# Transformer block with attention, pooling, gated fusion and top-two routed experts

A Trainium2 kernel in Tile, and a series of changes to it. Each change is traced through the code, then its result is given.

The kernel normalises and modulates the inputs, forms attention and pooling branches with weights split into two float32r parts, fuses them by sigmoid gates, and routes 256 tokens to two of 32 experts. Experts are handled in pairs: one-hot matmuls gather up to 64 tokens each, `gate_up`, `turn` and `down` compute the expert, and a matmul with `OT` adds the pair into four `ya` banks. Weights stream on the sync queue through seven ring pools with 20 slots in total, loaded two experts ahead, and an `If` block after expert 25 handles tokens beyond the capacity. PSUM is divided into four `acc`, two `two` and two `tmp` tiles. Data dependencies and slot releases order the engines, and `keep_in_program_order` pins the TensorE instructions of the expert phase outside the `If` block.

## The kernel

This version passes the check below.

~~~python
from contextlib import ExitStack
import concourse.bass as bass
import concourse.tile as tile
from concourse import mybir
from concourse.bass import ds
from concourse._compat import with_exitstack
F32 = mybir.dt.float32
F32R = mybir.dt.float32r
BF = mybir.dt.bfloat16
I32 = mybir.dt.int32
AF = mybir.ActivationFunctionType
OP = mybir.AluOpType
AX = mybir.AxisListType
PSUM = bass.MemoryType.PSUM
D = 1024
KD = 8
T = 256
H = 8
NE = 32
FE = 512
CAP = 64
OV = 25
EG = 2
ALPHA = 2.0 ** 0.25
EPS = 1e-5
NEG = -1e30
WINS = (2, 4, 8, 16)
PIECES = (slice(0, 512), slice(512, 768), slice(768, 1024))
@with_exitstack
def block_kernel(ctx, tc, x, cx, cols, rows, gate_bias, bands, w_mod, w_in, bias, w_grp, w_attn, w_pool, w_out,
                 w_rg, w_re, b_r, w_gate, w_up, w_down, out):
    nc = tc.nc
    P = 128
    keep = ctx.enter_context(tc.tile_pool(name="keep", bufs=1))
    longs = ExitStack()
    N = longs.enter_context(tc.tile_pool(name="N", bufs=1))
    ring = ctx.enter_context(tc.tile_pool(name="ring", bufs=8, side="right"))
    ps = ctx.enter_context(tc.tile_pool(name="ps", bufs=1, space=PSUM))
    V = nc.vector
    def acc(name):
        return ps.tile([P, 512], F32, tag="acc", bufs=4, name=name)
    def two(name):
        return ps.tile([P, 512], F32, tag="two", bufs=2, name=name)
    def tmpb(name):
        return ps.tile([P, 512], F32, tag="tmp", bufs=2, name=name)
    def big(shape, name):
        return ring.tile(shape, F32, tag="big", name=name)
    def split(hi, lo, src, low=None):
        nc.scalar.copy(hi, src)
        (low or V).tensor_sub(lo, src, hi.bitcast(F32))
    def mm3(o, ws, i0, ms, j0, start, stop):
        for n, (a, b) in enumerate(((0, 0), (0, 1), (1, 0))):
            nc.tensor.matmul(o, lhsT=ws[a][i0], rhs=ms[b][j0], start=start and n == 0, stop=stop and n == 2,
                             skip_group_check=True)
    def flat(t):
        return t.rearrange("p a b -> p (a b)")
    ALL = slice(None)
    colt = keep.tile([P, 84], F32, name="colt")
    nc.sync.dma_start(colt, cols)
    G_IN, B_IN, B_SH, B_SC, C_LAT, C_CTX, L1G, L1B, B_SH2, B_SC2, P_SC = range(0, 88, 8)
    ident = keep.tile([P, P], F32, name="ident")
    nc.gpsimd.memset(ident, 1.0)
    nc.gpsimd.affine_select(ident, ident, pattern=[[1, P]], compare_op=OP.is_equal, fill=0.0, base=0,
                            channel_multiplier=-1)
    epst = keep.tile([P, 1], F32, name="epst")
    nc.gpsimd.memset(epst, EPS)
    selc = N.tile([P, 2], F32, name="selc")
    nc.gpsimd.tensor_add(selc, ident[:, 0:2], ident[:, 32:34])
    nc.gpsimd.tensor_add(selc, selc, ident[:, 64:66])
    nc.gpsimd.tensor_add(selc, selc, ident[:, 96:98])
    ones = N.tile([P, P], F32, name="ones")
    nc.gpsimd.memset(ones, 1.0)
    onesb = N.tile([P, P], BF, name="onesb")
    nc.gpsimd.memset(onesb, 1.0)
    before = N.tile([P, P], BF, name="before")
    nc.gpsimd.affine_select(before, onesb, pattern=[[1, P]], compare_op=OP.is_gt, fill=0.0, base=0,
                            channel_multiplier=-1)
    iota = keep.tile([P, CAP], F32, name="iota")
    nc.gpsimd.iota(iota, pattern=[[1, CAP]], base=1, channel_multiplier=0, allow_small_or_imprecise_dtypes=True)
    zeros = N.tile([P, 256], F32, name="zeros")
    nc.gpsimd.memset(zeros, 0.0)
    rev = N.tile([P, NE], F32, name="rev")
    nc.gpsimd.iota(rev, pattern=[[-1, NE]], base=NE, channel_multiplier=0, allow_small_or_imprecise_dtypes=True)
    hrow = [N.tile([P, D], F32, name=f"hrow{i}") for i in range(2)]
    g2b = keep.tile([P, D], F32, name="g2b")
    sil = N.tile([P, KD, 32], F32, name="sil")
    kv = keep.tile([P, 8, 512], F32, tag="k16", name="kv")
    kT, vr = kv[:, 0:4, :], kv[:, 4:8, :]
    xbs = ExitStack()
    XB = xbs.enter_context(tc.tile_pool(name="XB", bufs=2))
    wss = ExitStack()
    W = wss.enter_context(tc.tile_pool(name="W", bufs=4))
    xas = ExitStack()
    XA = xas.enter_context(tc.tile_pool(name="XA", bufs=2))
    gts = ExitStack()
    G = gts.enter_context(tc.tile_pool(name="G", bufs=1))
    atts = ExitStack()
    Q = atts.enter_context(tc.tile_pool(name="Q", bufs=1))
    S1 = atts.enter_context(tc.tile_pool(name="S1", bufs=2))
    ctxs = ExitStack()
    C = ctxs.enter_context(tc.tile_pool(name="C", bufs=2))
    def x4(X, name, dt=F32):
        return X.tile([P, D], dt, tag="x4", bufs=2, name=name)
    def moments(src, name):
        st = keep.tile([P, 2, 6], F32, tag="st", bufs=2, name=name + "st")
        for i in range(2):
            V.bn_stats(st[:, i, :], src[i])
        mv = keep.tile([P, 4], F32, tag="mv", bufs=4, name=name + "mv")
        V.bn_aggr(mv[:, 0:2], flat(st))
        nc.scalar.activation(mv[:, 2:3], mv[:, 1:2], AF.Sqrt, bias=epst, scale=1.0)
        V.reciprocal(mv[:, 3:4], mv[:, 2:3])
        return mv
    def halves(t):
        return [t[:, 512 * j:512 * j + 512] for j in range(2)]
    V.memset(sil, 0.0)
    for j, c0 in enumerate((C_LAT, C_CTX)):
        with tc.high_priority():
            nc.scalar.activation(sil[:, :, j], colt[:, c0:c0 + 8], AF.Silu)
    mu4 = N.tile([P, 4], F32, name="mu4")
    with tc.high_priority():
        nc.scalar.activation(mu4[:, 0:1], epst, AF.Sqrt)
    w_in_k = w_in.rearrange("(k p) f -> p k f", p=P)
    w_mod_k = w_mod.rearrange("(k p) f -> p k f", p=P)
    wqs, wms = {}, {}
    def load_mod(k):
        wms[k] = big([P, KD, 2, P], f"wm{k}")
        for s in range(2):
            nc.sync.dma_start(wms[k][:, :, s, :], w_mod_k[:, :, D * s + P * k:D * s + P * k + P])
    def load_qk(k):
        if k % 2 == 0:
            wqs[k] = wqs[k + 1] = big([P, 2, D], f"wq{k}")
        nc.sync.dma_start(wqs[k][:, k % 2, :], w_in_k[:, k, 0:D])
    xn = []
    load_mod(0)
    for i in range(4):
        t = x4((XA, XB)[i // 2], f"xn{i}")
        nc.sync.dma_start(t, (x if i < 2 else cx)[P * (i % 2):P * (i % 2) + P, :])
        xn.append(t)
    load_qk(0)
    def normalise(i):
        mv = moments(halves(xn[i]), f"x{i}")
        if i % 2:
            V.tensor_scalar(xn[i], xn[i], mv[:, 0:1], mv[:, 3:4], op0=OP.subtract, op1=OP.mult)
        else:
            V.scalar_tensor_tensor(mv[:, 2:3], mv[:, 0:1], -1.0, mv[:, 3:4], op0=OP.mult, op1=OP.mult)
            nc.scalar.activation(xn[i], xn[i], AF.Identity, bias=mv[:, 2:3], scale=mv[:, 3:4])
    def wsplit(src, name, low=None):
        hi = W.tile([P, 512], F32R, tag="whi", name=name + "h")
        lo = W.tile([P, 512], F32R, tag="wlo", name=name + "l")
        split(hi, lo, src, low)
        return hi, lo
    hL = G.tile([P, 2, KD, 256], F32R, name="hL")
    hC = C.tile([P, 2, KD, 256], F32R, bufs=1, name="hC")
    hTs = [(t[:, 0], t[:, 1]) for t in (hL, hC)]
    qa = [two(f"qa{i}") for i in range(2)]
    ka = [acc(f"ka{i}") for i in range(4)]
    bst = Q.tile([P, H, 6, 64], F32, name="bst")
    qT = Q.tile([P, 4, 256], F32, name="qT")
    def modulation(k):
        if k:
            load_mod(k)
            load_qk(k)
        wm = wms[k]
        pm = tmpb(f"pm{k}")
        for j in range(KD):
            g = j % 4
            nc.tensor.matmul(pm[32 * g:32 * g + 32, 0:256], lhsT=sil[:, j, :], rhs=wm[:, j], start=j < 4,
                             stop=j >= 4)
        pms = C.tile([P, 2, P], F32, tag="pms", name=f"pms{k}")
        V.tensor_copy(flat(pms), pm[:, 0:256])
        for s in range(2):
            nc.tensor.matmul(pm[:, 256 + 2 * s:258 + 2 * s], lhsT=pms[:, s, :], rhs=selc, start=True, stop=True)
        mc = C.tile([P, 2, 2], F32, tag="mc", name=f"mc{k}")
        V.tensor_scalar(mc[:, 0], pm[:, 256:258], colt[:, B_SH + k:B_SH + k + 1], None, op0=OP.add)
        V.tensor_scalar(mc[:, 1], pm[:, 258:260], colt[:, B_SC + k:B_SC + k + 1], 1.0, op0=OP.add, op1=OP.add)
        sc = C.tile([P, 2, 2], F32, tag="sc", name=f"sc{k}")
        V.scalar_tensor_tensor(sc[:, 0], mc[:, 1], colt[:, B_IN + k:B_IN + k + 1], mc[:, 0], op0=OP.mult,
                               op1=OP.add)
        V.tensor_scalar(sc[:, 1], mc[:, 1], colt[:, G_IN + k:G_IN + k + 1], None, op0=OP.mult)
        return sc
    def modulate(k, sc, js):
        pt = tmpb(f"pt{k}{js[0]}")
        hm = C.tile([P, 512], F32, tag="hm", name=f"hm{k}{js[0]}")
        for i in range(2 * js[0], 2 * js[-1] + 2):
            nc.tensor.transpose(pt[:, P * i:P * i + P], xn[i][:, P * k:P * k + P], ident)
        for j in js:
            hs = slice(256 * j, 256 * j + 256)
            V.tensor_scalar(hm[:, hs], pt[:, hs], sc[:, 1, j:j + 1], sc[:, 0, j:j + 1], op0=OP.mult, op1=OP.add)
            split(hTs[j][0][:, k, :], hTs[j][1][:, k, :], hm[:, hs])
    def queries_keys(k):
        ws = wsplit(wqs[k][:, k % 2, 0:512], f"wqs{k}")
        for m in range(4):
            mm3(qa[m // 2][:, 256 * (m % 2):256 * (m % 2) + 256], ws, (ALL, slice(P * m, P * m + P)),
                hTs[0], (ALL, k), k == 0 and m % 2 == 0, k == 7)
        ws = wsplit(wqs[k][:, k % 2, 512:1024], f"wks{k}")
        for m in range(4):
            for j in range(2):
                mm3(ka[m][:, 256 * j:256 * j + 256], ws, (ALL, slice(P * m, P * m + P)), hTs[j], (ALL, k),
                    k == 0 and j == 0, k == 7)
    sc0 = modulation(0)
    for i in range(2):
        normalise(i)
    modulate(0, sc0, (0,))
    for i in range(2, 4):
        normalise(i)
    modulate(0, sc0, (1,))
    for k in range(KD):
        if k + 1 < KD:
            modulate(k + 1, modulation(k + 1), (0, 1))
        queries_keys(k)
    for i in range(2):
        nc.scalar.activation(flat(qT[:, 2 * i:2 * i + 2, :]), qa[i], AF.Copy, scale=0.125)
    for m in range(4):
        V.tensor_copy(kT[:, m, :], ka[m])
    nc.sync.dma_start(bst, bias)
    for r in range(2):
        b = bst[64 * r:64 * r + 64]
        v = b[:, :, :, 0:48].rearrange("p h j c -> p (h j) c")
        nc.gpsimd.affine_select(v, v, pattern=[[0, 48], [1, 48]], compare_op=OP.is_ge, fill=NEG, base=8,
                                channel_multiplier=-1)
        v = b[:, :, :, 16:64].rearrange("p h j c -> p (h j) c")
        nc.gpsimd.affine_select(v, v, pattern=[[0, 48], [-1, 48]], compare_op=OP.is_ge, fill=NEG, base=7 - 16,
                                channel_multiplier=1)
    gin, bin_ = (N.tile([P, D], F32, tag=f"bc{i}", name=f"gb{i}") for i in range(2))
    for i, t in enumerate((gin, bin_)):
        nc.sync.dma_start(t, rows[:, D * i:D * i + D].to_broadcast([P, D]))
    for i in range(2):
        nc.gpsimd.tensor_mul(hrow[i], xn[i], gin)
        nc.gpsimd.tensor_add(hrow[i], hrow[i], bin_)
    G2c = keep.tile([P, KD], F32, name="G2c")
    B2c = keep.tile([P, KD], F32, name="B2c")
    shc = N.tile([P, KD], F32, name="shc")
    scc = N.tile([P, KD], F32, name="scc")
    gbias = N.tile([P, 2, 256], F32, name="gbias")
    for j in range(4):
        nc.sync.dma_start(gbias[32 * j:32 * j + 1], gate_bias[j:j + 1])
    sums = []
    def mod_sum(n, E=V):
        wm = big([P, KD, 256], f"wr{n}")
        nc.sync.dma_start(wm, w_mod_k[:, :, 2048 + 256 * n:2304 + 256 * n])
        ms = N.tile([P, 256], F32, tag="ms", bufs=2, name=f"ms{n}")
        if E is V:
            V.tensor_scalar(ms, wm[:, 0, :], sil[:, 0, 0:1], None, op0=OP.mult)
            for k in range(1, KD):
                V.scalar_tensor_tensor(ms, wm[:, k, :], sil[:, k, 0:1], ms, op0=OP.mult, op1=OP.add)
        else:
            E.tensor_mul(wm, wm, sil[:, :, 0:1].to_broadcast([P, KD, 256]))
            for h in (4, 2):
                E.tensor_add(wm[:, 0:h], wm[:, 0:h], wm[:, h:2 * h])
            E.tensor_add(ms, wm[:, 0], wm[:, 1])
        if n // 4 in (0, 3):
            p = 32 * (n % 4)
            E.tensor_add(ms[p:p + 1], ms[p:p + 1], gbias[p:p + 1, n // 12])
        sums.append((n, ms))
    def mod_use():
        if not sums:
            return
        n, ms = sums.pop(0)
        if n // 4 in (0, 3):
            pb = tmpb(f"pb{n}")[:, 0:256]
            nc.tensor.matmul(pb, lhsT=ones, rhs=ms, start=True, stop=True)
            nc.scalar.copy((g2b if n // 4 else g1b)[:, 256 * (n % 4):256 * (n % 4) + 256], pb)
            return
        pb = tmpb(f"pb{n}")[:, 0:2]
        for kk in range(2):
            nc.tensor.matmul(pb[:, kk:kk + 1], lhsT=ms.rearrange("q (p kk) -> q kk p", kk=2)[:, kk, :],
                             rhs=ones[:, 0:1], start=True, stop=True)
        c = slice(2 * (n % 4), 2 * (n % 4) + 2)
        def cc(base):
            return colt[:, base + 2 * (n % 4):base + 2 * (n % 4) + 2]
        if n // 4 == 1:
            V.tensor_add(shc[:, c], pb, cc(B_SH2))
        else:
            V.tensor_add(scc[:, c], pb, cc(B_SC2))
            V.scalar_tensor_tensor(G2c[:, c], scc[:, c], 1.0, cc(L1G), op0=OP.add, op1=OP.mult)
            V.scalar_tensor_tensor(B2c[:, c], scc[:, c], 1.0, cc(L1B), op0=OP.add, op1=OP.mult)
            V.tensor_add(B2c[:, c], B2c[:, c], shc[:, c])
    def scores(n):
        tt, h = n // 8, n % 8
        hr = slice(64 * (h % 2), 64 * (h % 2) + 64)
        s = two(f"s{n}")
        nc.tensor.matmul(s, lhsT=qT[hr, h // 2, P * tt:P * tt + P], rhs=kT[hr, h // 2, :], start=True, stop=True)
        sb = S1.tile([P, 512], F32, tag="sb", bufs=4, name=f"sb{n}")
        mx = S1.tile([P, 8], F32, tag="mx", bufs=6, name=f"mx{n}")
        V.tensor_tensor_reduce(sb[:, 0:256], s[:, 0:256], flat(bst[:, h, 2 - 2 * tt:6 - 2 * tt, :]), 1.0,
                               -3.0e38, OP.add, OP.max, mx[:, 0:1])
        V.tensor_tensor_reduce(sb[:, 256:512], s[:, 256:512], zeros, 1.0, mx[:, 0:1], OP.add, OP.max, mx[:, 1:2])
        V.tensor_scalar(mx[:, 2:3], mx[:, 1:2], -1.0, None, op0=OP.mult)
        nc.scalar.activation(sb, sb, AF.Exp, bias=mx[:, 2:3], scale=1.0, accum_out=mx[:, 3:4])
        V.reciprocal(mx[:, 4:5], mx[:, 3:4])
        V.tensor_scalar(sb, sb, mx[:, 4:5], None, op0=OP.mult)
        sbs[n] = sb
    def turn_p(n):
        sb = sbs.pop(n)
        pt = tmpb(f"ptt{n}")
        for j in range(4):
            nc.tensor.transpose(pt[:, P * j:P * j + P], sb[:, P * j:P * j + P], ident)
        t = S.tile([P, 4, P], F32, tag="pT", bufs=4, name=f"pT{n}")
        nc.scalar.copy(flat(t), pt)
        pTs[n] = t
    sbs, done = {}, [3]
    for n in range(done[0]):
        scores(n)
    g1b = N.tile([P, D], F32, tag="bc0", name="g1b")
    va = [acc(f"va{i}") for i in range(4)]
    for k in range(KD):
        if k % 4 == 0:
            wv = big([P, 4, 512], f"wv{k}")
            nc.sync.dma_start(wv, w_in_k[:, k:k + 4, 1024:1536])
        mod_use()
        if k % 2 == 1:
            mod_sum(k // 2)
        ws = wsplit(wv[:, k % 4, :], f"wvs{k}")
        for i in range(4):
            mm3(va[i], hTs[i // 2], (ALL, k, slice(P * (i % 2), P * (i % 2) + P)), ws, (ALL, ALL), k == 0, k == 7)
    mod_use()
    for i in range(4):
        nc.scalar.copy(vr[:, i, :], va[i])
    ctxs.close()
    scrs = ExitStack()
    S = scrs.enter_context(tc.tile_pool(name="S", bufs=2))
    yaT = [x4(XA, f"yaT{i}", F32R).rearrange("p (k t) -> p k t", k=4) for i in range(2)]
    pTs = {}
    for i in range(16):
        for n in range(done[0], min(i + 3, 16)):
            scores(n)
        done[0] = max(done[0], min(i + 3, 16))
        turn_p(i)
        if i % 2 == 0:
            continue
        tt, m = i // 8, i % 8 // 2
        ts = slice(P * tt, P * tt + P)
        if m == 0:
            mod_use()
        if m == 1:
            mod_sum(4 + tt, nc.gpsimd)
        po = tmpb(f"po{tt}{m}")
        for j in range(4):
            for r in range(2):
                nc.tensor.matmul(po[64 * r:64 * r + 64, 0:P],
                                 lhsT=vr[:, j, 128 * m + 64 * r:128 * m + 64 * r + 64], rhs=pTs[i - 1 + r][:, j, :],
                                 start=j == 0, stop=j == 3)
        split(yaT[0][:, m, ts], yaT[1][:, m, ts], po[:, 0:P])
    scrs.close()
    atts.close()
    B = gts.enter_context(tc.tile_pool(name="B", bufs=1))
    ring2 = ctx.enter_context(tc.tile_pool(name="ring2", bufs=4, side="right"))
    wpa = keep.tile([P, 4, D], F32, tag="k16", name="wpa")
    band = big([P, 4, 2, 256], "band")
    nc.sync.dma_start(band, bands)
    ur = B.tile([P, 2, 512], F32, name="ur")
    ua = [two(f"ua{i}") for i in range(2)]
    for k in range(KD):
        if k % 4 == 0:
            wu = big([P, 4, 512], f"wu{k}")
            nc.sync.dma_start(wu, w_in_k[:, k:k + 4, 1536:2048])
        mod_use()
        if k in (1, 4):
            mod_sum(6 + k // 4)
        ws = wsplit(wu[:, k % 4, :], f"wus{k}")
        for i in range(2):
            mm3(ua[i], hTs[0], (ALL, k, slice(P * i, P * i + P)), ws, (ALL, ALL), k == 0, k == 7)
    for i in range(2):
        nc.scalar.copy(ur[:, i, :], ua[i])
    wgt = B.tile([P, 4, P], F32, name="wgt")
    nc.sync.dma_start(wgt, w_grp.rearrange("g i o -> i g o"))
    ypT = [x4(XB, f"ypT{i}", F32R).rearrange("p (k t) -> p k t", k=4) for i in range(2)]
    for g in range(4):
        pp = tmpb(f"pp{g}")
        for i, t0, t1 in ((0, 0, 136), (1, 136, 256), (1, 120, 136)):
            nc.tensor.matmul(pp[:, t0:t1], lhsT=ur[:, i, P * g:P * g + P], rhs=band[:, g, i, t0:t1],
                             start=i == 0, stop=i == 1, skip_group_check=True)
        pd = B.tile([P, 256], F32, tag="pd", bufs=2, name=f"pd{g}")
        nc.scalar.copy(pd, pp[:, 0:256])
        pq = tmpb(f"pq{g}")
        nc.tensor.matmul(pq[:, 0:256], lhsT=wgt[:, g, :], rhs=pd, start=True, stop=True)
        py = B.tile([P, 256], F32, tag="pd", bufs=2, name=f"py{g}")
        nc.scalar.activation(py, pq[:, 0:256], AF.Copy, scale=colt[:, P_SC + g:P_SC + g + 1])
        split(ypT[0][:, g, :], ypT[1][:, g, :], py)
    sg = [ring2.tile([P, KD, 256], F32, tag="big2", name=f"sg{b}") for b in range(2)]
    for b in range(2):
        ga = [acc(f"ga{b}{i}") for i in range(4)]
        for k in range(KD):
            if k % 2 == 0:
                wg = big([P, 2, D], f"wg{b}{k}")
                nc.sync.dma_start(wg, w_in_k[:, k:k + 2, 2048 + D * b:2048 + D * b + D])
            for j in range(2):
                ws = wsplit(wg[:, k % 2, 512 * j:512 * j + 512], f"wgs{b}{k}{j}", nc.gpsimd if j > b else V)
                for m in range(4):
                    mm3(ga[2 * j + m // 2][:, 256 * (m % 2):256 * (m % 2) + 256], ws,
                        (ALL, slice(P * m, P * m + P)), hTs[0], (ALL, k), k == 0 and m % 2 == 0, k == 7)
            mod_use()
            if k in ((0, 2, 4, 6), (2, 5))[b]:
                mod_sum(8 + k // 2 if b == 0 else 12 + k // 4)
        for i in range(4):
            nc.scalar.activation(flat(sg[b][:, 2 * i:2 * i + 2, :]), ga[i], AF.Sigmoid)
    gts.close()
    ring3 = ctx.enter_context(tc.tile_pool(name="ring3", bufs=3, side="right"))
    for b, w in enumerate((w_attn, w_pool)):
        wk = w.rearrange("(k p) f -> p k f", p=P)
        pj = [acc(f"pj{b}{i}") for i in range(4)]
        for k in range(4):
            if k % 2 == 0:
                wp = big([P, 2, D], f"wp{b}{k}") if b else wpa[:, k:k + 2, :]
                nc.sync.dma_start(wp, wk[:, k:k + 2, :])
            for j in range(2):
                ws = wsplit(wp[:, k % 2, 512 * j:512 * j + 512], f"wps{b}{k}{j}")
                for m in range(4):
                    mm3(pj[2 * j + m // 2][:, 256 * (m % 2):256 * (m % 2) + 256], ws,
                        (ALL, slice(P * m, P * m + P)), (yaT, ypT)[b], (ALL, k),
                        k == 0 and m % 2 == 0, k == 3)
            mod_use()
            if k == 1:
                mod_sum(14 + b)
        if b == 0:
            xas.close()
            ring5 = ctx.enter_context(tc.tile_pool(name="ring5", bufs=1, side="right"))
        if b == 1:
            mT = keep.tile([P, 2, KD, 256], F32R, tag="k16", name="mT")
        for i in range(4):
            s = flat(sg[b][:, 2 * i:2 * i + 2, :])
            V.tensor_mul(s, pj[i], s)
            if b == 1:
                o = flat(sg[0][:, 2 * i:2 * i + 2, :])
                nc.gpsimd.tensor_add(o, o, s)
                split(flat(mT[:, 0, 2 * i:2 * i + 2, :]), flat(mT[:, 1, 2 * i:2 * i + 2, :]), o)
    rw = N.tile([P, D], F32, tag="bc1", name="rw")
    wr, GW, BW = (rw[:, 288 * i:288 * i + 288].rearrange("p (k e) -> p k e", k=KD) for i in range(3))
    wr4 = wr.rearrange("p (a b) e -> p a b e", a=4)
    for w, e in ((w_rg, slice(0, 4)), (w_re, slice(4, 36))):
        for a in range(4):
            nc.sync.dma_start(wr4[:, a, :, e], w.rearrange("(a p b) e -> a p b e", a=4, b=2)[a])
    V.tensor_mul(GW, wr, G2c.unsqueeze(2).to_broadcast([P, KD, 36]))
    V.tensor_mul(BW, wr, B2c.unsqueeze(2).to_broadcast([P, KD, 36]))
    gb = N.tile([P, 72], F32, name="gb")
    for i, t in enumerate((GW, BW)):
        V.tensor_reduce(gb[:, 36 * i:36 * i + 36], t.rearrange("p k e -> p e k"), axis=AX.X, op=OP.add)
    brow = N.tile([1, 36], F32, name="brow")
    nc.sync.dma_start(brow, b_r)
    V.tensor_add(gb[0:1, 36:72], gb[0:1, 36:72], brow)
    pgb = tmpb("pgb")[:, 0:72]
    nc.tensor.matmul(pgb, lhsT=ones, rhs=gb, start=True, stop=True)
    gbs = N.tile([P, 72], F32, name="gbs")
    V.tensor_copy(gbs, pgb)
    w_out_k = w_out.rearrange("(k p) f -> p k f", p=P)
    pls = [two(f"pl{i}") for i in range(2)]
    rT = [x4(XB, f"rT{j}").rearrange("p (k t) -> p k t", k=4) for j in range(2)]
    mT2 = (mT[:, 0], mT[:, 1])
    rst = [N.tile([P, 2, 6], F32, name=f"rst{i}") for i in range(2)]
    def logits(j, i):
        for k in range(4):
            nc.tensor.matmul(pls[i][:, 0:36], lhsT=rT[j][:, k, P * i:P * i + P], rhs=GW[:, 4 * j + k, :],
                             start=j == 0 and k == 0, stop=j == 1 and k == 3)
    for j in range(2):
        cs = slice(512 * j, 512 * j + 512)
        oa = [acc(f"oa{i}{j}") for i in range(2)]
        todo = []
        for k in range(KD):
            if k % 4 == 0:
                wo = big([P, 4, 512], f"wo{j}{k}")
                nc.sync.dma_start(wo, w_out_k[:, k:k + 4, cs])
            nc.gpsimd.tensor_mul(wo[:, k % 4, :], wo[:, k % 4, :], g1b[:, cs])
            ws = wsplit(wo[:, k % 4, :], f"wos{j}{k}")
            if k < 4:
                for i in range(2):
                    mm3(oa[i], mT2, (ALL, k, slice(P * i, P * i + P)), ws, (ALL, ALL), k == 0, False)
            else:
                todo.append((k, ws))
        for i in range(2):
            ts = slice(P * i, P * i + P)
            for k, ws in todo:
                mm3(oa[i], mT2, (ALL, k, ts), ws, (ALL, ALL), False, k == 7)
            h = hrow[i][:, cs]
            V.scalar_tensor_tensor(h, h, ALPHA, oa[i], op0=OP.mult, op1=OP.add)
            V.bn_stats(rst[i][:, j, :], h)
            pt = tmpb(f"pth{i}{j}")
            hv = h.rearrange("p (a q b) -> p a b q", a=2, b=2)
            for k in range(4):
                nc.tensor.transpose(pt[:, P * k:P * k + P], hv[:, k // 2, k % 2, :], ident)
            nc.scalar.copy(rT[j][:, :, ts], pt.rearrange("p (a b) -> p a b", a=4))
        if j == 0:
            for i in range(2):
                logits(0, i)
    wss.close()
    ring4 = ctx.enter_context(tc.tile_pool(name="ring4", bufs=2, side="right"))
    mvs = []
    for i in range(2):
        logits(1, i)
    xbs.close()
    ring6 = ctx.enter_context(tc.tile_pool(name="ring6", bufs=1, side="right"))
    lg = N.tile([P, 2, 36], F32, name="lg")
    hx = keep.tile([P, 2, 2, KD, P], F32R, tag="k16", name="hx")
    for i in range(2):
        mv = N.tile([P, 5], F32, name=f"rmv{i}")
        V.bn_aggr(mv[:, 0:2], flat(rst[i]))
        nc.scalar.activation(mv[:, 2:3], mv[:, 1:2], AF.Sqrt, bias=epst, scale=1.0)
        V.reciprocal(mv[:, 3:4], mv[:, 2:3])
        V.tensor_scalar(mv[:, 4:5], mv[:, 3:4], -1.0, None, op0=OP.mult)
        mvs.append(mv)
    for i in range(2):
        V.scalar_tensor_tensor(lg[:, i, :], gbs[:, 0:36], mvs[i][:, 0:1], pls[i][:, 0:36], op0=OP.mult, op1=OP.subtract)
        V.scalar_tensor_tensor(lg[:, i, :], lg[:, i, :], mvs[i][:, 4:5], gbs[:, 36:72], op0=OP.mult, op1=OP.add)
    for i in range(2):
        hv = [hx[:, a, i].rearrange("p (a b) q -> p a b q", a=4) for a in range(2)]
        z = N.tile([P, D], F32, tag=f"bc{i}", name=f"z{i}")
        V.tensor_tensor(mvs[i][:, 2:3], mvs[i][:, 0:1], mvs[i][:, 4:5], op=OP.mult)
        for o, v in ((hv[0], hrow[i].rearrange("p (a q b) -> p a b q", a=4, b=2)), (z, hrow[i])):
            nc.scalar.activation(o, v, AF.Identity, bias=mvs[i][:, 2:3], scale=mvs[i][:, 3:4])
        nc.gpsimd.tensor_sub(hv[1], z.rearrange("p (a q b) -> p a b q", a=4, b=2), hv[0].bitcast(F32))
    def rt(shape, name):
        return N.tile(shape, F32, name=name)
    def kt(shape, name):
        return keep.tile(shape, F32, name=name)
    def bc(a, n):
        return a.unsqueeze(2).to_broadcast([P, 2, n])
    def ttr(o, a, b, op, m):
        V.tensor_tensor_reduce(o, a, b, 1.0, -3.0e38, op, OP.max, m)
    warm = two("warm")
    for _ in range(3):
        nc.tensor.matmul(warm[0:36], lhsT=lg[:, 1, :], rhs=hrow[1][:, 0:512], start=True, stop=True)
    gm = rt([P, 2], "gm")
    V.tensor_reduce(gm, lg[:, :, 0:4], axis=AX.X, op=OP.max)
    g4 = rt([P, 2, 4], "g4")
    gx = rt([P, 2], "gx")
    V.tensor_tensor(g4, lg[:, :, 0:4], bc(gm, 4), op=OP.is_equal)
    for i in range(2):
        ttr(g4[:, i], g4[:, i], rev[:, NE - 4:NE], OP.mult, gx[:, i:i + 1])
    for i in range(2):
        V.tensor_scalar(g4[:, i], g4[:, i], gx[:, i:i + 1], -3.0e38, op0=OP.not_equal, op1=OP.mult)
    se = [rt([P, 2, NE], f"se{j}") for j in range(2)]
    mm = rt([P, 2, 2], "mm")
    for i in range(2):
        ttr(se[0][:, i].rearrange("p (g e) -> p g e", g=4), lg[:, i, 4:36].rearrange("p (g e) -> p g e", g=4),
            g4[:, i, :].unsqueeze(2).to_broadcast([P, 4, 8]), OP.add, mm[:, i, 0:1])
    eq = [rt([P, 2, NE], f"eq{j}") for j in range(2)]
    oh = [kt([P, 2, NE], f"oh{j}") for j in range(2)]
    ox = rt([P, 2, 2], "ox")
    asg = N.tile([P, 2, NE], BF, name="asg")
    for j in range(2):
        V.tensor_tensor(eq[j], se[j], bc(mm[:, :, j], NE), op=OP.is_equal)
        for i in range(2):
            ttr(eq[j][:, i], eq[j][:, i], rev, OP.mult, ox[:, i, j:j + 1])
        for i in range(2):
            if j == 0:
                V.tensor_scalar(oh[0][:, i], eq[0][:, i], ox[:, i, 0:1], -3.0e38, op0=OP.is_equal, op1=OP.mult)
            else:
                V.scalar_tensor_tensor(asg[:, i], eq[1][:, i], ox[:, i, 1:2], oh[0][:, i], op0=OP.is_equal,
                                       op1=OP.add)
        if j == 0:
            for i in range(2):
                ttr(se[1][:, i], se[0][:, i], oh[0][:, i], OP.add, mm[:, i, 1:2])
            for i in range(2):
                V.tensor_scalar(oh[0][:, i], eq[0][:, i], ox[:, i, 0:1], None, op0=OP.is_equal)
    for i in range(2):
        V.tensor_scalar(oh[1][:, i], eq[1][:, i], ox[:, i, 1:2], None, op0=OP.is_equal)
    E = nc.gpsimd
    ge = kt([P, 2, 4], "ge")
    E.tensor_sub(ge, lg[:, :, 0:4], bc(gm, 4))
    nc.scalar.activation(ge, ge, AF.Exp)
    gs = kt([P, 2, 2], "gs")
    E.tensor_add(gs, ge[:, :, 0:2], ge[:, :, 2:4])
    E.tensor_add(gs[:, :, 0], gs[:, :, 0], gs[:, :, 1])
    ee = kt([P, 2], "ee")
    E.tensor_sub(ee, mm[:, :, 1], mm[:, :, 0])
    nc.scalar.activation(ee, ee, AF.Exp)
    dn = kt([P, 2], "dn")
    E.tensor_mul(dn, ee, gs[:, :, 0])
    E.tensor_add(dn, dn, gs[:, :, 0])
    pw = kt([P, 2, 2], "pw")
    V.reciprocal(pw[:, :, 0], dn)
    E.tensor_mul(pw[:, :, 1], pw[:, :, 0], ee)
    comb = keep.tile([P, 2, NE], F32, name="comb")
    E.tensor_mul(comb, oh[0], bc(pw[:, :, 0], NE))
    E.tensor_mul(oh[1], oh[1], bc(pw[:, :, 1], NE))
    E.tensor_add(comb, comb, oh[1])
    pos = keep.tile([P, 2, NE], F32, name="pos")
    for i in range(2):
        pl = tmpb(f"pc_{i}")
        if i == 1:
            nc.tensor.matmul(pl[:, 0:NE], lhsT=onesb, rhs=asg[:, 0, :], start=True, stop=False)
        nc.tensor.matmul(pl[:, 0:NE], lhsT=before, rhs=asg[:, i, :], start=i == 0, stop=True)
        V.scalar_tensor_tensor(pos[:, i, :], pl[:, 0:NE], 1.0, asg[:, i, :], op0=OP.add, op1=OP.mult)
    pl = tmpb("pcnt")
    for i in range(2):
        nc.tensor.matmul(pl[:, 0:NE], lhsT=onesb, rhs=asg[:, i, :], start=i == 0, stop=i == 1)
    cnt = keep.tile([P, 1], I32, name="cnt")
    V.tensor_reduce(cnt, pl[:, 0:NE], axis=AX.X, op=OP.max)
    longs.close()
    M = ctx.enter_context(tc.tile_pool(name="M", bufs=2))
    ring7 = ctx.enter_context(tc.tile_pool(name="ring7", bufs=1, side="right"))
    pinned = [True]
    def pin(ins):
        return tc.keep_in_program_order(ins) if pinned[0] else ins
    def mm(*a, **k):
        return pin(nc.tensor.matmul(*a, **k))
    def tr(*a):
        return pin(nc.tensor.transpose(*a))
    def dispatch(n, posv, combv, io, tag):
        w = n * CAP
        OH = keep.tile([P, 2, EG * CAP], F32R, tag="OH", name="OH" + tag)[:, :, 0:w]
        OG = M.tile([P, 2, w], F32, tag="OG", name="OG" + tag)
        for i in range(2):
            o = OH[:, i, :].rearrange("p (e s) -> p e s", e=n)
            V.tensor_tensor(o, io.unsqueeze(1).to_broadcast([P, n, CAP]),
                            posv[:, i, :].unsqueeze(2).to_broadcast([P, n, CAP]), op=OP.is_equal)
        for i in range(2):
            o = OH[:, i, :].rearrange("p (e s) -> p e s", e=n)
            V.tensor_tensor(OG[:, i, :].rearrange("p (e s) -> p e s", e=n), o.bitcast(F32),
                            combv[:, i, :].unsqueeze(2).to_broadcast([P, n, CAP]), op=OP.mult)
        xg = M.tile([P, KD, w], F32, tag="xg", name="xg" + tag)
        def step(k2):
            pd = tmpb("pd" + tag + str(k2))
            for kk in range(2):
                k = 2 * k2 + kk
                for a in range(4):
                    mm(pd[:, w * kk:w * kk + w], lhsT=hx[:, a % 2, a // 2, k, :],
                                     rhs=OH[:, a // 2, :], start=a == 0, stop=a == 3)
                src = pd[:, w * kk:w * kk + w]
                if kk:
                    nc.scalar.activation(xg[:, k, :], src, AF.Identity, bias=B2c[:, k:k + 1], scale=G2c[:, k:k + 1])
                else:
                    V.tensor_scalar(xg[:, k, :], src, G2c[:, k:k + 1], B2c[:, k:k + 1], op0=OP.mult, op1=OP.add)
        return xg, OG, step
    def gate_up(xg, c0, wgu, tag, mid=None):
        gu = two("gu" + tag).rearrange("p (a b) -> p a b", a=2)
        for k in range(KD):
            if mid:
                mid(k)
            w = wgu(k)
            for f in range(2):
                mm(gu[64 * f:64 * f + 64], lhsT=xg[:, k, c0:c0 + CAP],
                                 rhs=w[:, :, 256 * f:256 * f + 256], start=k == 0, stop=k == 7)
        si = M.tile([P, 256], F32, tag="si", bufs=1, name="si" + tag)
        nc.scalar.activation(si, gu[:, 0, :], AF.Silu)
        V.tensor_mul(si, gu[:, 1, :], si)
        return si
    def turn(si, tag):
        pt = tmpb("pat" + tag)
        for m in range(2):
            tr(pt[:, P * m:P * m + P], si[:, P * m:P * m + P], ident)
        aT = M.tile([P, 2, 2, CAP], F32, tag="aT", bufs=2, name="aT" + tag)
        nc.scalar.copy(aT.rearrange("p a b c -> p (a b c)"), pt[:, 0:256])
        return aT
    def down(aT, wd, ypt, par, tag, part=None):
        y = tmpb("y" + tag) if part is None else part[0]
        for f in range(4) if part is None else part[1]:
            w = wd(f)
            for d in range(2):
                mm(y[64 * d:64 * d + 64], lhsT=aT[:, f % 2, f // 2, :],
                                 rhs=w[:, 512 * d:512 * d + 512], start=f == 0, stop=f == 3)
        if f != 3:
            return
        yp = ypt()
        for d in range(2):
            V.tensor_mul(yp[64 * par:64 * par + 64, 512 * d:512 * d + 512], y[64 * d:64 * d + 64],
                         g2b[64 * d:64 * d + 64, 512 * d:512 * d + 512])
        return yp
    def spread_back(OG, c0, n, tag):
        po = tmpb("pot" + tag)
        for i in range(2):
            tr(po[0:n, P * i:P * i + P], OG[:, i, c0:c0 + n], ident)
        OT = M.tile([P, 256], F32, tag="OT", bufs=1, name="OT" + tag)
        V.tensor_copy(OT[0:n], po[0:n, 0:256])
        return OT
    r1, r2, r3, r4 = (ring, "big"), (ring2, "big2"), (ring3, "big3"), (ring4, "big4")
    order = [r2] * 2 + [r3] * 3 + [r1] * 4 + [r2] * 2 + [r1] * 4 + [r4] * 2 + [(ring6, "big6"), (ring7, "big7")]
    order.insert(5, (ring5, "big5"))
    slot = [0]
    def wtile(shape, name):
        r, t = order[slot[0] % 20]
        slot[0] += 1
        return r.tile(shape, F32, tag=t, name=name)
    def load_gate_up(e, between=None):
        ts = []
        for q in range(4):
            if between and q == 3:
                between()
            t = wtile([P, 2, 2, 512], f"wgu{e}_{q}")
            for s, w in enumerate((w_gate, w_up)):
                nc.sync.dma_start(t[:, s], w[e].rearrange("(a p b) f -> a p b f", a=4, b=2)[q])
            ts.append(t)
        return lambda k: ts[k // 2][:, :, k % 2, :]
    def load_down(e):
        ts = []
        for q in range(2):
            t = wtile([P, 2, D], f"wd{e}_{q}")
            wk = w_down[e].rearrange("(k p) f -> p k f", p=P)
            for c in PIECES if e == NE - 1 and q == 1 else (ALL,):
                nc.sync.dma_start(t[:, :, c], wk[:, 2 * q:2 * q + 2, c])
            ts.append(t)
        return lambda f: ts[f // 2][:, f % 2, :]
    ya = [[acc(f"ya{i}{d}") for d in range(2)] for i in range(2)]
    def group(e0, n):
        es = slice(e0, e0 + n)
        return dispatch(n, pos[:, :, es], comb[:, :, es], iota, f"d{e0}")
    def overflow():
        with tc.For_i(0, NE, 1) as ev:
            pe = M.tile([P, 2, 2], F32, tag="pe", bufs=1, name="pe")
            V.tensor_copy(pe[:, 0, :].unsqueeze(2), pos[:, :, ds(ev, 1)])
            V.tensor_copy(pe[:, 1, :].unsqueeze(2), comb[:, :, ds(ev, 1)])
            def wgu(k):
                t = M.tile([P, 2, 512], F32, tag="yp", bufs=1, name=f"owg{k}")
                for s, w in enumerate((w_gate, w_up)):
                    nc.gpsimd.dma_start(t[:, s:s + 1, :],
                                      w[ds(ev, 1)].rearrange("o (a p b) f -> p (o a) b f", a=4, b=2)[:, k // 2, k % 2:k % 2 + 1, :])
                return t
            def wd(f):
                t = M.tile([P, 1, D], F32, tag="yp", bufs=1, name=f"owd{f}")
                nc.gpsimd.dma_start(t, w_down[ds(ev, 1)].rearrange("o (k p) f -> p (o k) f", p=P)[:, f:f + 1, :])
                return t[:, 0, :]
            for b in range(1, T // CAP):
                io = M.tile([P, CAP], F32, tag="io", bufs=1, name=f"io{b}")
                V.tensor_scalar(io, iota, float(CAP * b), None, op0=OP.add)
                xg, OG, step = dispatch(1, pe[:, 0, :].unsqueeze(2), pe[:, 1, :].unsqueeze(2), io, f"o{b}")
                si = gate_up(xg, 0, wgu, f"o{b}", lambda k: k % 2 or step(k // 2))
                yp = down(turn(si, f"o{b}"), wd, lambda: M.tile([P, D], F32, tag="yp", bufs=1, name=f"ypo{b}"), 0, f"o{b}")
                OT = spread_back(OG, 0, CAP, f"o{b}")
                for i in range(2):
                    for d in range(2):
                        cs = slice(512 * d, 512 * d + 512)
                        po = tmpb(f"po{b}{i}{d}")
                        mm(po, lhsT=OT[0:CAP, P * i:P * i + P], rhs=yp[0:CAP, cs], start=True,
                                         stop=True)
                        V.tensor_add(res[:, i, cs], res[:, i, cs], po)
    def two_rows(i, name):
        r, t = wtile([P, 2, D], name + "r"), wtile([P, 2, D], name)
        nc.sync.dma_start(r[0:1], rows[:, D * i:D * i + 2 * D])
        for j in range(2):
            for d in range(2):
                c = slice(512 * d, 512 * d + 512)
                nc.gpsimd.partition_broadcast(t[:, j, c], r[0:1, j, c])
        return t
    def first_residual():
        r = wtile([P, 2, D], "res")
        l1 = two_rows(2, "l1")
        for i in range(2):
            o = r[:, i]
            a, b = (hx[:, j, i].rearrange("p (a b) q -> p a b q", a=4).bitcast(F32) for j in range(2))
            V.tensor_add(o.rearrange("p (a q b) -> p a b q", a=4, b=2), a, b)
            V.scalar_tensor_tensor(o, o, ALPHA, l1[:, 0], op0=OP.mult, op1=OP.mult)
            V.scalar_tensor_tensor(o, l1[:, 1], ALPHA, o, op0=OP.mult, op1=OP.add)
        return r
    loaded, groups, acts, outs = {}, {}, {}, {}
    def last_two(e):
        wds = [[], []]
        def ld(i, q):
            t = wtile([P, 2, D], f"wd{e + i}_{q}")
            wk = w_down[e + i].rearrange("(k p) f -> p k f", p=P)
            for c in PIECES if i and q else (ALL,):
                nc.sync.dma_start(t[:, :, c], wk[:, 2 * q:2 * q + 2, c])
            wds[i].append(t)
        gus = [load_gate_up(e), load_gate_up(e + 1, lambda: ld(0, 0))]
        for i, q in ((0, 1), (1, 0), (1, 1)):
            ld(i, q)
        loaded[e], loaded[e + 1] = ((gus[i], lambda f, ts=wds[i]: ts[f // 2][:, f % 2, :]) for i in range(2))
    def load_ahead(e):
        if e < NE - 2:
            loaded[e] = (load_gate_up(e), load_down(e))
        elif e == NE - 2:
            last_two(e)
    def finish(e, part=None):
        if e % 2 == 0 and e // 2 not in outs:
            OG = groups[e // 2][1]
            outs[e // 2] = (spread_back(OG, 0, 2 * CAP, f"e{e}"), M.tile([P, D], F32, tag="yp", bufs=1, name=f"yp{e}"))
        yp = outs[e // 2][1]
        down(acts[e], loaded[e][1], lambda: yp, e % 2, f"e{e}", part)
    def gather_pair(g):
        OT, yp = outs[g]
        for i in range(2):
            for d in range(2):
                mm(ya[i][d], lhsT=OT[:, P * i:P * i + P], rhs=yp[:, 512 * d:512 * d + 512],
                                 start=g == 0, stop=False)
    load_ahead(0)
    load_ahead(1)
    groups[0] = group(0, EG)
    acts_in = {}
    def ahead(g):
        if g not in groups:
            groups[g] = group(EG * g, EG)
            for k2 in range(4):
                groups[g][2](k2)
    for e in range(NE):
        if e == OV - 1:
            res = first_residual()
        load_ahead(e + 2)
        if e == NE - 4:
            l2 = two_rows(4, "l2")
        ahead(e // 2)
        def mid(k):
            if e == 0 and k % 2 == 0:
                groups[0][2](k // 2)
            if e == NE - 1 and k == 1:
                acts[e - 1] = turn(acts_in.pop(e - 1), f"e{e - 1}")
            if e == NE - 1 and k == 6:
                finish(e - 1, (y30, (0, 1)))
        if e == NE - 1:
            y30 = tmpb(f"ye{e - 1}")
        si = gate_up(groups[e // 2][0], CAP * (e % 2), loaded[e][0], f"e{e}", mid)
        if e == NE - 2:
            gather_pair(e // 2 - 1)
            acts_in[e] = si
        elif e == NE - 1:
            finish(e - 1, (y30, (2, 3)))
            acts[e] = turn(si, f"e{e}")
        else:
            if e % 2 == 0 and e and e != OV + 1:
                gather_pair(e // 2 - 1)
            if e % 2 == 1 and e != OV:
                ahead(e // 2 + 1)
            acts[e] = turn(si, f"e{e}")
            finish(e)
            if e == OV:
                gather_pair(e // 2)
        if e == OV:
            most = nc.values_load(cnt[0:1, 0:1], min_val=0, max_val=T)
            with tc.If(most > CAP):
                pinned[0] = False
                overflow()
                pinned[0] = True
        if e == OV + 1:
            for i in range(2):
                for d in range(2):
                    mm(ya[i][d], lhsT=ident, rhs=res[:, i, 512 * d:512 * d + 512], start=False,
                                     stop=False)
    aT = acts[NE - 1]
    wd = loaded[NE - 1][1]
    OT, yp = outs[NE // 2 - 1]
    ys = [t(f"yl{n}") for n, t in enumerate((two, two, tmpb))]
    def piece(n, fs):
        c, y = PIECES[n], ys[n]
        w = (c.stop - c.start) // 2
        for f in fs:
            for d in range(2):
                mm(y[64 * d:64 * d + 64, 0:w], lhsT=aT[:, f % 2, f // 2, :],
                                 rhs=wd(f)[:, c.start + w * d:c.start + w * d + w], start=f == 0, stop=f == 3)
        if fs[-1] == 3:
            for d in range(2):
                o = slice(c.start + w * d, c.start + w * d + w)
                V.tensor_mul(yp[64:128, o], y[64 * d:64 * d + 64, 0:w], g2b[64 * d:64 * d + 64, o])
    def gather(n):
        c = PIECES[n]
        for i in range(2):
            mm(ya[i][c.start // 512][:, c.start % 512:c.start % 512 + c.stop - c.start],
                             lhsT=OT[:, P * i:P * i + P], rhs=yp[:, c], start=False, stop=n != 1)
    for n in range(3):
        piece(n, (0, 1))
    for n in range(3):
        piece(n, (2, 3))
        if n:
            gather(n - 1)
    gather(2)
    l2g, l2b = l2[:, 0], l2[:, 1]
    fx = tc.keep_in_program_order
    fin = keep.tile([P, 2, D], F32, tag="k16", name="fin")
    mvs = []
    for i in range(2):
        st = M.tile([P, 4, 6], F32, name=f"fst{i}", bufs=1)
        for j in range(4):
            V.bn_stats(st[:, j, :], ya[i][j // 2][:, 256 * (j % 2):256 * (j % 2) + 256])
        mv = M.tile([P, 5], F32, name=f"fmv{i}", bufs=1)
        V.bn_aggr(mv[:, 0:2], flat(st))
        nc.scalar.activation(mv[:, 2:3], mv[:, 1:2], AF.Sqrt, bias=epst, scale=1.0)
        V.reciprocal(mv[:, 3:4], mv[:, 2:3])
        mvs.append(mv)
    for i in range(2):
        for d in range(2):
            cs = slice(512 * d, 512 * d + 512)
            f = fin[:, i, cs]
            fx(V.scalar_tensor_tensor(f, ya[i][d], mvs[i][:, 0:1], l2g[:, cs], op0=OP.subtract, op1=OP.mult))
            if i == 0:
                nc.scalar.activation(f, f, AF.Copy, scale=mvs[i][:, 3:4])
                fx(nc.gpsimd.tensor_add(f, f, l2b[:, cs]))
            else:
                fx(V.scalar_tensor_tensor(f, f, mvs[i][:, 3:4], l2b[:, cs], op0=OP.mult, op1=OP.add))
            fx(nc.sync.dma_start(out[P * i:P * i + P, cs], f))
def kernel(**inputs):
    import numpy as np
    import concourse.bacc as bacc
    from concourse.bass_utils import run_bass_kernel_spmd as run
    a = {k: np.asarray(v) for k, v in inputs.items()}
    def col(v):
        return np.asarray(v).reshape(-1, 128).T
    def pair(v):
        return np.asarray(v).reshape(4, 128, 2).transpose(1, 0, 2).reshape(128, 8)
    b_mod = a["b_mod"][0]
    arrays = {}
    arrays["x"] = a["x"][0]
    arrays["ctx"] = a["ctx"][0]
    arrays["cols"] = np.concatenate(
        [col(a["ln_in_g"]), col(a["ln_in_b"]), col(b_mod[0:1024]), col(b_mod[1024:2048]), col(a["c"][0]),
         col(a["c_ctx"]), pair(a["ln1_g"][0]), pair(a["ln1_b"][0]), pair(b_mod[3072:4096]), pair(b_mod[4096:5120]),
         col(a["pool_scale"][0])], axis=1)
    arrays["rows"] = np.concatenate(
        [a["ln_in_g"], a["ln_in_b"], a["ln1_g"][0], a["ln1_b"][0], a["ln2_g"][0], a["ln2_b"][0]])[None]
    arrays["gate_bias"] = np.stack([b_mod[2048:3072].reshape(4, 256), b_mod[5120:6144].reshape(4, 256)], axis=1)
    s, t = np.arange(256)[:, None], np.arange(256)[None, :]
    bands = []
    for w in WINS:
        lo, hi = np.maximum(t - w // 2, 0), np.minimum(t + w // 2, 256)
        bands.append(((s >= lo) & (s < hi)) / np.float32(hi - lo) - (s == t))
    arrays["bands"] = np.stack(bands).astype(np.float32).reshape(4, 2, 128, 256).transpose(2, 0, 1, 3)
    arrays["w_mod"] = a["w_mod"][0]
    arrays["w_in"] = a["w_in"][0]
    qc = np.arange(64)
    col_off = np.clip(qc[None, :] - qc[:, None], -15, 15) + 15
    row_off = np.arange(6)[None, :] + 5 - np.arange(2)[:, None]
    rpb = a["rpb"][0]
    bias = rpb[:, row_off[:, :, None, None], col_off[None, None]]
    arrays["bias"] = bias.transpose(1, 3, 0, 2, 4).reshape(128, 8, 6, 64)
    for n in ("w_pool_grp", "w_attn_proj", "w_pool_proj", "w_out", "w_router_group", "w_router_expert"):
        arrays[n] = a[n][0]
    arrays["b_r"] = np.concatenate([a["b_router_group"][0], a["b_router_expert"][0]])[None]
    for n in ("w_expert_gate", "w_expert_up", "w_expert_down"):
        arrays[n] = a[n][0]
    nc = bacc.Bacc("TRN2", target_bir_lowering=False, num_devices=1)
    feed, args = {}, []
    for n, v in arrays.items():
        v = np.ascontiguousarray(v)
        feed[f"in_{n}_dram"] = v
        args.append(nc.dram_tensor(f"in_{n}_dram", v.shape, mybir.dt.from_np(v.dtype), kind="ExternalInput").ap())
    args.append(nc.dram_tensor("out_0_dram", (T, D), F32, kind="ExternalOutput").ap())
    with tile.TileContext(nc) as tc:
        block_kernel(tc, *args)
    r = run(nc, [feed], core_ids=[0])
    return r.results[0]["out_0_dram"].reshape(1, T, D)
~~~

## The check

Each version is built for the chip and then run in the instruction-level simulator with its race detector on. The run must end, and the outputs must be finite and agree with the reference within bounds. A version can fail by a data race (a PSUM bank conflict among them), a semaphore race, a deadlock, NaN or inf, wrong values, a read of memory that it has not written, or a refusal by the build. The simulator fills memory that was never written with NaN and refuses most reads of bytes that still belong to an earlier tile. Tile gives a tile its slot at its first write; tiles of one tag take their slots in the order in which the code first writes them, while other ready work may be reordered; a deadlock over slots is found when the kernel is built.

## Change 1, to the kernel above

~~~diff
--- before.py
+++ after.py
@@ -588,7 +588,7 @@
     longs.close()
     M = ctx.enter_context(tc.tile_pool(name="M", bufs=2))
     ring7 = ctx.enter_context(tc.tile_pool(name="ring7", bufs=1, side="right"))
-    pinned = [True]
+    pinned, half = [False], []
     def pin(ins):
         return tc.keep_in_program_order(ins) if pinned[0] else ins
     def mm(*a, **k):
@@ -642,13 +642,15 @@
         nc.scalar.copy(aT.rearrange("p a b c -> p (a b c)"), pt[:, 0:256])
         return aT
     def down(aT, wd, ypt, par, tag, part=None):
-        y = tmpb("y" + tag) if part is None else part[0]
-        for f in range(4) if part is None else part[1]:
+        y = half.pop() if half else tmpb("y" + tag)
+        fs = part or range(4)
+        for f in fs:
             w = wd(f)
             for d in range(2):
                 mm(y[64 * d:64 * d + 64], lhsT=aT[:, f % 2, f // 2, :],
                                  rhs=w[:, 512 * d:512 * d + 512], start=f == 0, stop=f == 3)
         if f != 3:
+            half.append(y)
             return
         yp = ypt()
         for d in range(2):
@@ -762,14 +764,15 @@
         if e % 2 == 0 and e // 2 not in outs:
             OG = groups[e // 2][1]
             outs[e // 2] = (spread_back(OG, 0, 2 * CAP, f"e{e}"), M.tile([P, D], F32, tag="yp", bufs=1, name=f"yp{e}"))
-        yp = outs[e // 2][1]
+        OT, yp = outs[e // 2]
         down(acts[e], loaded[e][1], lambda: yp, e % 2, f"e{e}", part)
-    def gather_pair(g):
-        OT, yp = outs[g]
-        for i in range(2):
-            for d in range(2):
-                mm(ya[i][d], lhsT=OT[:, P * i:P * i + P], rhs=yp[:, 512 * d:512 * d + 512],
-                                 start=g == 0, stop=False)
+        if not half:
+            acts.pop(e)
+        if e % 2 == 1:
+            for i in range(2):
+                for d in range(2):
+                    mm(ya[i][d], lhsT=OT[:, P * i:P * i + P], rhs=yp[:, 512 * d:512 * d + 512],
+                                     start=e == 1, stop=e == NE - 1)
     load_ahead(0)
     load_ahead(1)
     groups[0] = group(0, EG)
@@ -785,44 +788,37 @@
         load_ahead(e + 2)
         if e == NE - 4:
             l2 = two_rows(4, "l2")
-        ahead(e // 2)
         def mid(k):
             if e == 0 and k % 2 == 0:
                 groups[0][2](k // 2)
-            if e == NE - 1 and k == 1:
+            if e - 1 in acts_in and k == 1:
                 acts[e - 1] = turn(acts_in.pop(e - 1), f"e{e - 1}")
+            if e - 1 in acts and k == 2:
+                if e != NE - 1:
+                    finish(e - 1)
             if e == NE - 1 and k == 6:
-                finish(e - 1, (y30, (0, 1)))
-        if e == NE - 1:
-            y30 = tmpb(f"ye{e - 1}")
-        si = gate_up(groups[e // 2][0], CAP * (e % 2), loaded[e][0], f"e{e}", mid)
-        if e == NE - 2:
-            gather_pair(e // 2 - 1)
-            acts_in[e] = si
-        elif e == NE - 1:
-            finish(e - 1, (y30, (2, 3)))
-            acts[e] = turn(si, f"e{e}")
-        else:
-            if e % 2 == 0 and e and e != OV + 1:
-                gather_pair(e // 2 - 1)
-            if e % 2 == 1 and e != OV:
-                ahead(e // 2 + 1)
-            acts[e] = turn(si, f"e{e}")
+                finish(e - 1, (0, 1))
+        if e == 32:
+            pinned[0] = True
+        if e % 2 == 0 and e:
+            ahead(e // 2)
+        acts_in[e] = gate_up(groups[e // 2][0], CAP * (e % 2), loaded[e][0], f"e{e}", mid)
+        if e in (0, OV):
+            acts[e] = turn(acts_in.pop(e), f"e{e}")
             finish(e)
-            if e == OV:
-                gather_pair(e // 2)
+        if e % 2 == 1 and e != OV and e + 1 < NE:
+            ahead(e // 2 + 1)
         if e == OV:
             most = nc.values_load(cnt[0:1, 0:1], min_val=0, max_val=T)
             with tc.If(most > CAP):
-                pinned[0] = False
                 overflow()
-                pinned[0] = True
         if e == OV + 1:
             for i in range(2):
                 for d in range(2):
                     mm(ya[i][d], lhsT=ident, rhs=res[:, i, 512 * d:512 * d + 512], start=False,
                                      stop=False)
-    aT = acts[NE - 1]
+    finish(NE - 2, (2, 3))
+    aT = turn(acts_in.pop(NE - 1), f"e{NE - 1}")
     wd = loaded[NE - 1][1]
     OT, yp = outs[NE // 2 - 1]
     ys = [t(f"yl{n}") for n, t in enumerate((two, two, tmpb))]
@@ -846,11 +842,8 @@
         piece(n, (0, 1))
     for n in range(3):
         piece(n, (2, 3))
-        if n:
-            gather(n - 1)
-    gather(2)
+        gather(n)
     l2g, l2b = l2[:, 0], l2[:, 1]
-    fx = tc.keep_in_program_order
     fin = keep.tile([P, 2, D], F32, tag="k16", name="fin")
     mvs = []
     for i in range(2):
@@ -866,13 +859,13 @@
         for d in range(2):
             cs = slice(512 * d, 512 * d + 512)
             f = fin[:, i, cs]
-            fx(V.scalar_tensor_tensor(f, ya[i][d], mvs[i][:, 0:1], l2g[:, cs], op0=OP.subtract, op1=OP.mult))
+            V.scalar_tensor_tensor(f, ya[i][d], mvs[i][:, 0:1], l2g[:, cs], op0=OP.subtract, op1=OP.mult)
             if i == 0:
                 nc.scalar.activation(f, f, AF.Copy, scale=mvs[i][:, 3:4])
-                fx(nc.gpsimd.tensor_add(f, f, l2b[:, cs]))
+                nc.gpsimd.tensor_add(f, f, l2b[:, cs])
             else:
-                fx(V.scalar_tensor_tensor(f, f, mvs[i][:, 3:4], l2b[:, cs], op0=OP.mult, op1=OP.add))
-            fx(nc.sync.dma_start(out[P * i:P * i + P, cs], f))
+                V.scalar_tensor_tensor(f, f, mvs[i][:, 3:4], l2b[:, cs], op0=OP.mult, op1=OP.add)
+            nc.sync.dma_start(out[P * i:P * i + P, cs], f)
 def kernel(**inputs):
     import numpy as np
     import concourse.bacc as bacc
~~~

The change drops the pinned order of the expert phase, defers most experts' `turn` and `finish` into the next expert's `mid`, passes partial outputs through `half`, and folds pair accumulation into `finish`. Two things are to be checked: whether every expert is finished once and every pair enters `ya` once, and whether `si`, `OT`, `yp` and the weight slots stay unclaimed by later tiles until their deferred readers are done.

Experts 0 and 25 run `turn` and `finish` in their own iteration; `down` reaches f = 3, `half` stays empty and `acts.pop(e)` removes the entry, so the next `mid` finds nothing. Every other expert up to 29 is turned at k = 1 and finished at k = 2 of the next `gate_up`. For expert 30, parts (0, 1) leave `y` in `half` and the entry in `acts`; `finish(NE - 2, (2, 3))` takes both away, and no other `tmp` tile is first written in between. Odd experts 1 to 29 add pairs 0 to 14, the first with `start=e == 1`, and `gather` adds pair 15 once.

`si` is written after k = 7, its predecessor transposed by k = 1. A pair's `OT` and `yp` are first written in its even `finish` and last read in its odd one (pair 15's in `gather`), before the next pair's. Pair 12 ends before `overflow` takes those tags.

Weights have 20 slots at six tiles per expert. Loads issued in iteration e wait only for reads coded before the expert loop, for the reads of `res` and the `l1` rows, coded by iteration 26, and for reads by already loaded experts: through expert e, or `finish(28)` in iteration 29 for `l2`. No load waits on itself.

Verdict: it passes the check.

Result: the version passed the check.

## Change 2, to the kernel above

~~~diff
--- before.py
+++ after.py
@@ -367,9 +367,9 @@
     ypT = [x4(XB, f"ypT{i}", F32R).rearrange("p (k t) -> p k t", k=4) for i in range(2)]
     for g in range(4):
         pp = tmpb(f"pp{g}")
-        for i, t0, t1 in ((0, 0, 136), (1, 136, 256), (1, 120, 136)):
-            nc.tensor.matmul(pp[:, t0:t1], lhsT=ur[:, i, P * g:P * g + P], rhs=band[:, g, i, t0:t1],
-                             start=i == 0, stop=i == 1, skip_group_check=True)
+        for i in range(2):
+            nc.tensor.matmul(pp[:, 0:256], lhsT=ur[:, i, P * g:P * g + P], rhs=band[:, g, i, :], start=i == 0,
+                             stop=i == 1)
         pd = B.tile([P, 256], F32, tag="pd", bufs=2, name=f"pd{g}")
         nc.scalar.copy(pd, pp[:, 0:256])
         pq = tmpb(f"pq{g}")
@@ -516,7 +516,7 @@
     def ttr(o, a, b, op, m):
         V.tensor_tensor_reduce(o, a, b, 1.0, -3.0e38, op, OP.max, m)
     warm = two("warm")
-    for _ in range(3):
+    for _ in range(4):
         nc.tensor.matmul(warm[0:36], lhsT=lg[:, 1, :], rhs=hrow[1][:, 0:512], start=True, stop=True)
     gm = rt([P, 2], "gm")
     V.tensor_reduce(gm, lg[:, :, 0:4], axis=AX.X, op=OP.max)
~~~

The change computes each pooling band product as two full 256-column matmuls instead of three partial-column ones, and issues four `warm` matmuls instead of three. Two things are to be checked: whether `start` on the first matmul and accumulation by the second leave the complete band sum in every column of `pp`, and whether `warm` can take its `two` slot and is read by nothing.

`bands` stores all 256 target columns for each source half, with zeros outside the window. With the widest window, 16, sources 0 to 127 reach targets 0 to 135 and sources 128 to 255 reach 121 to 255. The DMA into `band` and the two copies into `ur` write every element, so the zeros multiply finite data. The i = 0 matmul has `start`, which clears the bank's bits and overwrites columns 0 to 255; the i = 1 matmul finds all 256 bits set and adds. Both write `pp`, which orders them, and the Trainium skill's TensorE page says matmuls complete in program order. Each column holds both halves' sum, and the group is regular without `skip_group_check`.

`two` has two slots, owned by `pls[0]` and `pls[1]`. Their last readers are the first writes into `lg`, and `warm`'s operand `lg[:, 1, :]` follows the read of `pls[1]`, so a slot becomes free. Each of the four matmuls overwrites `warm[0:36]` with `start=True`, from fully written `lg` and `hrow[1]`. No line reads `warm`; its slot is released after the fourth, for a later `gu`.

Verdict: it passes the check.

Result: the version passed the check.

## Change 3, on top of change 1

~~~diff
--- before.py
+++ after.py
@@ -766,8 +766,6 @@
             outs[e // 2] = (spread_back(OG, 0, 2 * CAP, f"e{e}"), M.tile([P, D], F32, tag="yp", bufs=1, name=f"yp{e}"))
         OT, yp = outs[e // 2]
         down(acts[e], loaded[e][1], lambda: yp, e % 2, f"e{e}", part)
-        if not half:
-            acts.pop(e)
         if e % 2 == 1:
             for i in range(2):
                 for d in range(2):
~~~

The change removes the `acts.pop(e)` that followed `down` in `finish`, so entries of `acts` remain after their expert is finished. Two things are to be checked: whether the test `e - 1 in acts` in `mid` still lets each pair be added into `ya` exactly once, and whether `aT`, `OT`, `yp` and the down weights still own their slots at every call of `finish`.

`mid` looks up only `e - 1`, so a remaining entry matters where `finish` already ran in the expert's own iteration: `if e in (0, OV):`, experts 0 and 25. At e = 1 `finish(0)` repeats and rewrites the same rows of `yp`; an even expert adds nothing to `ya`. At e = 26, k = 2, `finish(25)` repeats and adds pair 12 to `ya` a second time. That is a fault in values, visible only in a run; slots are settled earlier, at the build.

`yp` has bufs=1. The last access to `yp24` is now the repeated `finish(25)`, coded after the `If` block. The block writes `owg0` in the same tag, so it waits for `yp24`. The repeated `finish(25)` needs a new `tmp` tile for `y`, and tiles of that tag are first written in code order, after the block's own `tmp` tiles. The block waits for `finish(25)`, and `finish(25)` for the block.

`wd25_0` and `wd25_1` stay held too; with four tiles of expert 27 and two of 28 they fill all eight `big` slots, so `wgu28_3` cannot load. The build deadlocks.

Verdict: it deadlocks.

Result: the version deadlocked.

~~~text
DeadlockException: Deadlock detected!
Tile owg0_5230 (needed by I-5193, BassTileConditionalBlock from kernel.py::811) is waiting for a slot of tag 'yp' of pool 'M' (bufs=1); all of that tag's slots are held by yp24_5132.
Tile wgu28_3_5635 (needed by I-5636, InstDMACopy from kernel.py::682) is waiting for a slot of tag 'big' of pool 'ring' (bufs=8); all of that tag's slots are held by wd25_0_4934, wd25_1_4936, wd27_0_5113, wgu27_1_5104, wgu27_2_5107, wgu27_3_5110, wgu28_1_5629, wgu28_2_5632.
Tile wgu29_0_5732 (needed by I-5733, InstDMACopy from kernel.py::682) is waiting for a slot of tag 'big4' of pool 'ring4' (bufs=2); all of that tag's slots are held by res_5031, wd28_1_5640.
[cut]
~~~

## Change 4, to the kernel above

~~~diff
--- before.py
+++ after.py
@@ -628,7 +628,7 @@
                 mid(k)
             w = wgu(k)
             for f in range(2):
-                mm(gu[64 * f:64 * f + 64], lhsT=xg[:, k, c0:c0 + CAP],
+                nc.tensor.matmul(gu[64 * f:64 * f + 64], lhsT=xg[:, k, c0:c0 + CAP],
                                  rhs=w[:, :, 256 * f:256 * f + 256], start=k == 0, stop=k == 7)
         si = M.tile([P, 256], F32, tag="si", bufs=1, name="si" + tag)
         nc.scalar.activation(si, gu[:, 0, :], AF.Silu)
@@ -637,7 +637,7 @@
     def turn(si, tag):
         pt = tmpb("pat" + tag)
         for m in range(2):
-            tr(pt[:, P * m:P * m + P], si[:, P * m:P * m + P], ident)
+            nc.tensor.transpose(pt[:, P * m:P * m + P], si[:, P * m:P * m + P], ident)
         aT = M.tile([P, 2, 2, CAP], F32, tag="aT", bufs=2, name="aT" + tag)
         nc.scalar.copy(aT.rearrange("p a b c -> p (a b c)"), pt[:, 0:256])
         return aT
~~~

The change issues the matmuls of `gate_up` and the transposes of `turn` directly, outside the pinned program order that the other expert-phase TensorE instructions keep. Two things are to be checked: whether the `tmp`, `two` and weight slots can always be freed when free instructions mix with pinned ones, and whether data dependencies alone keep the `gu` accumulation and the reads of `si` and `aT` in order.

A free instruction still cannot open a tile ahead of an earlier one of its tag. Each `gu` is emptied by the Silu and `V.tensor_mul` before the second `gu` after it is written, and `two` has two slots. Each `pat` is emptied by one copy; `pd` and `pot` are likewise emptied in their own step, and the long-lived `y30`, first written at k = 6, is finished before the next `pat`. So waits for PSUM slots and for pinned predecessors point to earlier code. Loads issued in iteration e wait only for reads coded before the expert loop, for the reads of `res` and the `l1` rows, coded by iteration 26, and for reads by experts through e, for `l2` up to `finish(28)` in iteration 28; those experts' weights were requested in earlier iterations. No circle forms.

All 16 `gate_up` matmuls of an expert write one `gu` bank, so write dependencies keep k = 0, with `start`, first in each 64-partition half and k = 7 before the Silu. `si` has one slot: the next Silu waits for both transposes of `turn`. For expert 30 these stand at k = 1 of the last `gate_up`, ahead of the next `si`. `aT` has two slots, and the pinned `down` matmuls wait for its copy by data.

Verdict: it passes the check.

Result: the version passed the check.

## Change 5, on top of change 1

~~~diff
--- before.py
+++ after.py
@@ -764,15 +764,14 @@
         if e % 2 == 0 and e // 2 not in outs:
             OG = groups[e // 2][1]
             outs[e // 2] = (spread_back(OG, 0, 2 * CAP, f"e{e}"), M.tile([P, D], F32, tag="yp", bufs=1, name=f"yp{e}"))
-        OT, yp = outs[e // 2]
+        yp = outs[e // 2][1]
         down(acts[e], loaded[e][1], lambda: yp, e % 2, f"e{e}", part)
-        if not half:
-            acts.pop(e)
-        if e % 2 == 1:
-            for i in range(2):
-                for d in range(2):
-                    mm(ya[i][d], lhsT=OT[:, P * i:P * i + P], rhs=yp[:, 512 * d:512 * d + 512],
-                                     start=e == 1, stop=e == NE - 1)
+    def gather_pair(g):
+        OT, yp = outs[g]
+        for i in range(2):
+            for d in range(2):
+                mm(ya[i][d], lhsT=OT[:, P * i:P * i + P], rhs=yp[:, 512 * d:512 * d + 512],
+                                 start=g == 0, stop=False)
     load_ahead(0)
     load_ahead(1)
     groups[0] = group(0, EG)
@@ -788,6 +787,7 @@
         load_ahead(e + 2)
         if e == NE - 4:
             l2 = two_rows(4, "l2")
+        ahead(e // 2)
         def mid(k):
             if e == 0 and k % 2 == 0:
                 groups[0][2](k // 2)
~~~

The change takes the pair accumulation out of `finish` into a function `gather_pair`, removes `acts.pop(e)`, and calls `ahead(e // 2)` at the start of each expert's iteration. Two things are to be checked: whether every pair's product still reaches `ya`, beginning with a `start` matmul, and whether `mid` calls `finish` only for experts not yet finished and whose tiles still own their slots.

`gather_pair` is defined, but no line calls it. The remaining writers of `ya` are the `lhsT=ident` matmuls at `e == OV + 1` and `gather`, all with `start=False`. Pairs 0 to 14 therefore never reach `ya`, and nothing clears its bits first. These are faults that need a run to show; the build settles slots before that. The added `ahead(e // 2)` dispatches no group earlier than the existing even-expert call.

Without `acts.pop(e)`, experts 0 and 25, finished in their own iterations, are still in `acts` for the next `mid`. At e = 1 the repeat only rewrites `yp`. At e = 26, k = 2, `finish(25)` runs again: `down` reads `wd25_0` and `wd25_1` and multiplies into `yp24`.

That multiply is coded after the `If` block, whose `owg0` needs the only `yp` slot, held by `yp24`. The multiply reads a new `tmp` tile, which by tag order is first written after the block's `tmp` tiles. The block thus waits for the multiply and the multiply for the block. The held `wd25` tiles also keep two of eight `big` slots from `wgu28_3`. The build deadlocks.

Verdict: it deadlocks.

Result: the version deadlocked.

~~~text
DeadlockException: Deadlock detected!
Tile owg0_5178 (needed by I-5141, BassTileConditionalBlock from kernel.py::813) is waiting for a slot of tag 'yp' of pool 'M' (bufs=1); all of that tag's slots are held by yp24_5084.
Tile wgu28_3_5583 (needed by I-5584, InstDMACopy from kernel.py::682) is waiting for a slot of tag 'big' of pool 'ring' (bufs=8); all of that tag's slots are held by wd25_0_4890, wd25_1_4892, wd27_0_5065, wgu27_1_5056, wgu27_2_5059, wgu27_3_5062, wgu28_1_5577, wgu28_2_5580.
Tile wgu29_0_5676 (needed by I-5677, InstDMACopy from kernel.py::682) is waiting for a slot of tag 'big4' of pool 'ring4' (bufs=2); all of that tag's slots are held by res_4987, wd28_1_5588.
[cut]
~~~
